# A change to a kernel

A Trainium2 kernel in Tile for eight cores. Each change is traced through the code before it is run; then its result is given, and at the end why.

## The inputs

From the reference program:

~~~python
D_MODEL = 2048
BATCH = 1
SEQ = 256
DEPTH = 1
D_MIX = D_MODEL
D_CONF = D_MIX // 2
D_SC = D_MIX - D_CONF
CONF_KERNEL = 31
SC_KERNEL = 3
D_IN_PROJ = 2 * D_CONF + 3 * D_SC
PEER_HEADS = 8
N_KEYS = 128
N_EXPERTS = N_KEYS * N_KEYS
D_KEY = 256
D_HALF = D_KEY // 2
TOPK_HALF = 16
TOPK = 16
TOKEN_BLOCK = 128
LN_EPS = 1e-5
DEEPNORM_ALPHA = (2.0 * DEPTH) ** 0.25
DEEPNORM_BETA = (8.0 * DEPTH) ** -0.25
kernel_name = 'hybrid_conformer_shortconv_peer_layer'
_drawn_inputs = setup_float32
def setup_float32(seed: int = 0) -> dict:
    key = jax.random.key(0)
    ks = jax.random.split(key, 20)
    f32 = jnp.float32
    L = DEPTH
    def nrm(k, shape, scale):
        return jax.random.normal(k, shape, f32) * scale
    return {
        'x': jax.random.normal(ks[0], (BATCH, SEQ, D_MODEL), f32),
        'w_in': nrm(ks[1], (L, D_MODEL, D_IN_PROJ), D_MODEL ** -0.5),
        'b_in': nrm(ks[2], (L, D_IN_PROJ), 0.02),
        'conf_conv_w': nrm(ks[3], (L, CONF_KERNEL, D_CONF), CONF_KERNEL ** -0.5),
        'conf_conv_b': nrm(ks[4], (L, D_CONF), 0.02),
        'conf_ln_g': 1.0 + nrm(ks[5], (L, D_CONF), 0.02),
        'conf_ln_b': nrm(ks[6], (L, D_CONF), 0.02),
        'sc_conv_w': nrm(ks[7], (L, SC_KERNEL, D_SC), SC_KERNEL ** -0.5),
        'sc_conv_b': nrm(ks[8], (L, D_SC), 0.02),
        'w_out': nrm(ks[9], (L, D_MIX, D_MODEL), D_MIX ** -0.5 * DEEPNORM_BETA),
        'b_out': nrm(ks[10], (L, D_MODEL), 0.02),
        'ln1_g': 1.0 + nrm(ks[11], (L, D_MODEL), 0.02),
        'ln1_b': nrm(ks[12], (L, D_MODEL), 0.02),
        'w_q': nrm(ks[13], (L, D_MODEL, PEER_HEADS * D_KEY), D_MODEL ** -0.5),
        'sub_keys': nrm(ks[14], (L, PEER_HEADS, 2, N_KEYS, D_HALF), D_HALF ** -0.5),
        'peer_u': nrm(ks[15], (L, N_EXPERTS, D_MODEL), D_MODEL ** -0.5),
        'peer_v': nrm(ks[16], (L, N_EXPERTS, D_MODEL), DEEPNORM_BETA),
        'ln2_g': 1.0 + nrm(ks[17], (L, D_MODEL), 0.02),
        'ln2_b': nrm(ks[18], (L, D_MODEL), 0.02),
    }
def setup_float32(seed=0):
    import zlib
    import numpy as np
    out = dict(_drawn_inputs(seed))
    spreads = {}
    factors = {'conf_ln_g': 2.901, 'conf_ln_b': 3.508, 'sc_conv_b': 2.734, 'ln2_g': 2.826, 'ln2_b': 2.842}
    for name, (base, spread) in spreads.items():
        noise = np.random.default_rng([zlib.crc32(name.encode()), seed]).standard_normal(out[name].shape)
        drawn = base * np.exp(spread * noise) if base else spread * noise
        out[name] = __import__('jax').numpy.asarray(drawn.astype(out[name].dtype))
    for name, factor in factors.items():
        out[name] = (out[name] * factor).astype(out[name].dtype)
    return out
def setup_inputs():
    return {k: jnp.asarray(v).astype(jnp.bfloat16) for k, v in setup_float32(0).items()}
~~~

## The kernel

This version passes the check below. Parts that the changes do not touch are left out, as marked.

~~~python
import numpy as np
import ml_dtypes
import concourse.bass as bass
import concourse.tile as tile
from concourse import mybir
BF = mybir.dt.bfloat16
F16 = mybir.dt.float16
F32 = mybir.dt.float32
U32 = mybir.dt.uint32
AF = mybir.ActivationFunctionType
OP = mybir.AluOpType
AX = mybir.AxisListType
GROUPS = [list(range(8))]
ALL = ("core_a", "core_b", "hbm")
ALPHA = 2.0 ** 0.25
EPS = 1e-5
NEG = -3.0e38
def input_shard_spec():
    return {
        "conf_conv_w": (None, None, ALL),
        "conf_conv_b": (None, ALL),
        "sc_conv_w": (None, None, ALL),
        "sc_conv_b": (None, ALL),
        "w_out": (None, None, ALL),
        "b_out": (None, ALL),
        "w_q": (None, None, ALL),
        "sub_keys": (None, ALL, None, None, None),
        "peer_u": (None, ALL, None),
        "peer_v": (None, ALL, None),
    }
def _constants():
    c = np.zeros((128, 128 * 11), np.float32)
    c[:, 0:128] = np.eye(128)
    c[:, 128:256] = np.arange(128)[None, :]
    p = np.arange(128)
    for g in range(8):
        c[p, 256 + g * 128 + g * 16 + p % 16] = 1.0
    c[:, 1280:1408] = 0.125 * ((p[:, None] % 16) == (p[None, :] % 16))
    return c.astype(ml_dtypes.bfloat16)
def kernel(tc, ins, outs):
    nc = tc.nc
    out = outs[0]
    pid = nc.partition_id()
    pidv = nc.vector.partition_id()
    pidg = nc.gpsimd.partition_id()
    const_d = nc.inline_tensor(_constants())
    E = mybir.EngineType
    from contextlib import ExitStack
    with ExitStack() as st:
        per = st.enter_context(tc.sbuf_pool(name="per", bufs=1))
        ust = st.enter_context(tc.sbuf_pool(name="ust", bufs=5))
        utp = st.enter_context(tc.sbuf_pool(name="utp", bufs=16))
        pst = st.enter_context(tc.psum_pool(name="pst", bufs=2))
        psm = st.enter_context(tc.psum_pool(name="psm", bufs=5))
        psf = st.enter_context(tc.psum_pool(name="psf", bufs=1))
        st.enter_context(tc.manual_schedule(engines={E.PE, E.Activation, E.DVE, E.SP, E.Pool}))
        def gate(dma, trigger):
            tc.add_manual_dep(dma.ins, trigger.ins.name, mybir.DependencyInfo(mybir.DependencyClass.Sync, mybir.DependencyReason.DATA), reason="send first")
        cst = per.tile([128, 256], BF, name="cst")
        identb = cst[:, 0:128]
        iota = cst[:, 128:256]
        ident16 = per.tile([128, 128], F16, name="ident16")
        ones16 = per.tile([128, 128], F16, name="ones16")
        comb = per.tile([128, 128], F32, name="comb")
        vec = per.tile([128, 128], BF, name="vec")
        vecb = per.tile([128, 128], BF, name="vecb")
        vecT = per.tile([128, 48], F32, name="vecT")
        vecbT = per.tile([128, 52], F32, name="vecbT")
        keysT = per.tile([128, 2, 128], BF, name="keysT")
        r_mine = [per.tile([128, 258 + 8 * j], F16, name=f"r_mine{j}") for j in range(2)]
        r_all = [per.tile([128, 8, 258 + 8 * j], F16, name=f"r_all{j}") for j in range(2)]
        rt_mine = per.tile([128, 2, 260], F16, name="rt_mine")
        rt_all = per.tile([128, 2, 260], F16, name="rt_all")
        lnb = per.tile([128, 2, 256], F16, name="lnb")
        rstd_r = per.tile([128, 256], F16, name="rstd_r")
        mean_r = per.tile([128, 256], F32, name="mean_r")
        tiny = per.tile([128, 96], F32, name="tiny")
        qT = per.tile([128, 2, 256], F16, name="qT")
        s_sb = per.tile([128, 4, 128], F32, name="s_sb")
        dgp = st.enter_context(tc.sbuf_pool(name="dgp", bufs=2))
        wp = st.enter_context(tc.sbuf_pool(name="wp", bufs=3))
        p1 = tc.sbuf_pool(name="p1", bufs=1)
        ph1 = p1.__enter__()
        x_sb = ph1.tile([128, 2, 2048], BF, name="x_sb")
        xT = ph1.tile([128, 16, 256], BF, name="xT")
        win = ph1.tile([128, 5, 16, 128], BF, name="win")
        wout = ph1.tile([128, 16, 256], BF, name="wout")
        wq = ph1.tile([128, 16, 256], BF, name="wq")
        diag = ph1.tile([128, 34, 128], BF, name="diag")
        glu = ph1.tile([128, 288], F16, name="glu")
        scp = ph1.tile([128, 258], F16, name="scp")
        sg = ph1.tile([128, 256], F32, name="sg")
        cc_sb = ph1.tile([128, 256], F32, name="cc_sb")
        cs_sb = ph1.tile([128, 256], F32, name="cs_sb")
        sq = ph1.tile([128, 2, 256], BF, name="sq")
        a_mine = ph1.tile([128, 264], F16, name="a_mine")
        s_mine = ph1.tile([128, 256], F16, name="s_mine")
        a_all = ph1.tile([128, 8, 264], F16, name="a_all")
        s_all = ph1.tile([128, 8, 256], F16, name="s_all")
        a_n = ph1.tile([128, 8, 256], F16, name="a_n")
        yT = ph1.tile([128, 8, 256], F16, name="yT")
        keys = ph1.tile([128, 2, 128], BF, name="keys")
        r_tmp = ph1.tile([128, 2, 256], F16, name="r_tmp")
        xresg = ph1.tile([128, 2, 256], F32, name="xresg")
        xres = ph1.tile([128, 2, 256], F32, name="xres")
        ones32 = per.tile([128, 128], F32, name="ones32")
        dum = per.tile([128, 8], F32, name="dum")
        x = ins["x"]
        w_in = ins["w_in"]
        win_v = w_in[0].rearrange("(k p) (s c) -> p s k c", p=128, s=5)
        peer_u = ins["peer_u"][0].rearrange("(e p) d -> e p d", p=128)
        peer_v = ins["peer_v"][0].rearrange("(e p) d -> e p d", p=128)
        w_out_v = ins["w_out"][0].rearrange("(k p) c -> p k c", p=128)
        b_in = ins["b_in"][0].rearrange("(s c) -> s c", s=5)
        def load_win(s, lo, hi):
            return nc.sync.dma_start(out=win[:, s, lo:hi], in_=win_v[:, s, lo:hi, bass.ds(pid * 128, 128)])
        nc.vector.memset(ones16[:], 1.0)
        nc.vector.memset(vec[:], 0.0)
        nc.vector.memset(vecb[:], 0.0)
        nc.vector.memset(dum[:], 0.0)
        nc.scalar.dma_start(out=cst[:], in_=const_d[:, 0:256])
        nc.sync.dma_start(out=x_sb[:, 0, :], in_=x[0, 0:128, :])
        nc.sync.dma_start(out=vec[0:5, :], in_=b_in[:, bass.ds(pid * 128, 128)])
        nc.sync.dma_start(out=x_sb[:, 1, :], in_=x[0, 128:256, :])
        nc.scalar.dma_start(out=vec[5:36, :], in_=ins["conf_conv_w"][0])
        nc.scalar.dma_start(out=vec[36:37, :], in_=ins["conf_conv_b"][:, :])
        nc.gpsimd.dma_start(out=vec[37:40, :], in_=ins["sc_conv_w"][0])
        nc.gpsimd.dma_start(out=vec[40:41, :], in_=ins["sc_conv_b"][:, :])
        nc.gpsimd.dma_start(out=vec[41:43, :], in_=ins["b_out"][0].rearrange("(a c) -> a c", c=128))
        load_win(1, 0, 8)
        load_win(1, 8, 16)
        load_win(0, 0, 8)
        load_win(0, 8, 16)
        load_win(3, 0, 16)
        load_win(4, 0, 16)
        load_win(2, 0, 16)
        nc.gpsimd.dma_start(out=vecb[0:8, :], in_=ins["conf_ln_g"][0].rearrange("(a c) -> a c", c=128))
        nc.gpsimd.dma_start(out=vecb[8:16, :], in_=ins["conf_ln_b"][0].rearrange("(a c) -> a c", c=128))
        nc.gpsimd.dma_start(out=vecb[16:32, :], in_=ins["ln1_g"][0].rearrange("(a c) -> a c", c=128))
        nc.gpsimd.dma_start(out=vecb[32:48, :], in_=ins["ln1_b"][0].rearrange("(a c) -> a c", c=128))
        ln1_own = bass.ds(pid * 2, 2)
        nc.gpsimd.dma_start(out=vecb[48:50, :], in_=ins["ln1_g"][0].rearrange("(a c) -> a c", c=128)[ln1_own, :])
        nc.gpsimd.dma_start(out=vecb[50:52, :], in_=ins["ln1_b"][0].rearrange("(a c) -> a c", c=128)[ln1_own, :])
        nc.gpsimd.dma_start(out=keys[:], in_=ins["sub_keys"][0, 0].rearrange("h n c -> n h c"))
        nc.scalar.activation(dum[:, 0:1], dum[:, 1:2], AF.Sigmoid)
        nc.vector.tensor_copy(ident16[:], identb)
        mhalf = per.tile([128, 2], F32, name="mhalf")
        nc.vector.memset(mhalf[:], -0.5)
        nc.vector.memset(ones32[:], 1.0)
        ebase = per.tile([128, 16], F32, name="ebase")
        nc.vector.memset(ebase[:], float(np.e))
        nc.vector.memset(glu[:, 0:30], 0.0)
        nc.vector.memset(scp[:, 0:2], 0.0)
        pw = psf.tile([128, 128], F32, name="pr")
        def warm(n):
            for _ in range(n):
                nc.tensor.matmul(pw[:], lhsT=ones16[:], rhs=ones16[:], start=True, stop=True)
        warm(28)
        def x_transpose(tt, h):
            pt = pst.tile([128, 8, 128], BF, name="pt")
            for k in range(8):
                nc.tensor.transpose(pt[:, k], x_sb[:, tt, (h * 8 + k) * 128:(h * 8 + k + 1) * 128], identb)
            dst = xT[:, h * 8:(h + 1) * 8, tt * 128:(tt + 1) * 128]
            if h == 0:
                nc.vector.tensor_copy(dst, pt[:])
            else:
                nc.scalar.copy(dst, pt[:])
        x_transpose(0, 0)
        x_transpose(0, 1)
        x_transpose(1, 0)
        x_transpose(1, 1)
        pv = pst.tile([128, 128], BF, name="pt")
        nc.tensor.transpose(pv[:], vec[:], identb)
        nc.vector.tensor_copy(vecT[:], pv[:, 0:48])
        def col(i):
            return vecT[:, i:i + 1]
        def colb(i):
            return vecbT[:, i:i + 1]
        for k in range(31):
            if k < 26:
                nc.vector.tensor_scalar(diag[:, k], identb, col(5 + k), None, OP.mult)
            else:
                nc.scalar.activation(diag[:, k], identb, AF.Copy, scale=col(5 + k))
        hp = {}
        def in_proj(s, lo=0, hi=16):
            if lo == 0:
                hp[s] = psm.tile([128, 256], F32, name="mm")
            for k in range(lo, hi):
                nc.tensor.matmul(hp[s][:], lhsT=win[:, s, k, :], rhs=xT[:, k, :], start=(k == 0), stop=(k == 15))
        in_proj(1)
        nc.scalar.activation(sg[:], hp[1][:], AF.Sigmoid, bias=col(1))
        in_proj(0)
        nc.vector.scalar_tensor_tensor(glu[:, 30:286], hp[0][:], col(0), sg[:], OP.add, OP.mult)
        nc.scalar.activation(dum[:, 0:1], dum[:, 1:2], AF.Silu)
        for k in range(3):
            nc.vector.tensor_scalar(diag[:, 31 + k], identb, col(37 + k), None, OP.mult)
        for j in range(2):
            nc.vector.tensor_scalar(
                xres[:, j], xT[:, bass.ds(pidv * 2 + j, 1), :].rearrange("p a t -> p (a t)"), ALPHA, col(41 + j), OP.mult, OP.add
            )
        pc = psm.tile([128, 256], F32, name="mm")
        for k in range(31):
            nc.tensor.matmul(pc[:], lhsT=diag[:, k], rhs=glu[:, k:k + 256], start=(k == 0), stop=(k == 30))
        nc.scalar.activation(sq[:, 0], pc[:], AF.Square, bias=col(36))
        nc.vector.tensor_scalar(a_mine[:, 0:256], pc[:], col(36), None, OP.add)
        def send_stats(dst, v_list, q_list, n):
            ps = psm.tile([128, 4], F32, name="mm")
            m = len(v_list)
            for tt in range(2):
                for o, lst in ((0, v_list), (2, q_list)):
                    for j in range(m):
                        nc.tensor.matmul(ps[:, o + tt:o + tt + 1], lhsT=lst[j][:, tt * 128:(tt + 1) * 128], rhs=ones16[:, 0:1], start=(j == 0), stop=(j == m - 1))
            d32 = dst.bitcast(F32)
            nc.vector.tensor_scalar(d32[:, 0:2], ps[:, 0:2], 1.0 / n, None, OP.mult)
            nc.scalar.activation(d32[:, 2:4], ps[:, 2:4], AF.Copy, bias=EPS / 8, scale=1.0 / n)
        in_proj(3, 0, 4)
        send_stats(a_mine[:, 256:264], [a_mine[:, 0:256]], [sq[:, 0]], 1024)
        def bcast(cc, i, dst, src):
            return cc.remote_dma_broadcast_einops(dst[:].bitcast(U32), src[:].bitcast(U32), remote_sem=cc.sems[i], repeat="R p f -> S p R f")
        def ln_stats(every, off, base):
            t = tiny[:, base:base + 16]
            nc.vector.tensor_reduce(t[:, 0:4], every[:, :, off:off + 8].bitcast(F32).rearrange("p r s -> p s r"), AX.X, OP.add)
            for tt in range(2):
                nc.vector.scalar_tensor_tensor(t[:, 4 + tt:5 + tt], t[:, tt:tt + 1], t[:, tt:tt + 1], t[:, 2 + tt:3 + tt], OP.mult, OP.subtract)
            nc.vector.tensor_scalar(t[:, 4:6], t[:, 4:6], -1.0, EPS, OP.mult, OP.max)
            nc.gpsimd.tensor_tensor(t[:, 8:10], t[:, 4:6], mhalf[:], OP.pow)
        def diag_rows(dst, v, f32=False):
            dg = dgp.tile([128, 2, 128], F32 if f32 else F16, name="dg32" if f32 else "dg")
            one = ones32 if f32 else ones16
            for j in range(2):
                nc.vector.tensor_scalar(dg[:, j], ident16[:], v[:, j:j + 1], None, OP.mult)
            ps = psm.tile([128, 256], F32, name="mm")
            nc.tensor.matmul(ps[:], lhsT=one[:], rhs=dg[:].rearrange("p a b -> p (a b)"), start=True, stop=True)
            nc.scalar.copy(dst, ps[:])
        def ln_rows():
            t = tiny[:, 0:16]
            nc.vector.tensor_tensor(t[:, 10:12], t[:, 0:2], t[:, 8:10], OP.mult)
            diag_rows(lnb[:, 0, :], t[:, 8:10])
            diag_rows(lnb[:, 1, :], t[:, 10:12])
        un = {}
        def load_u(et):
            un[et] = ust.tile([128, 2048], BF, name="un")
            return nc.sync.dma_start(out=un[et][:], in_=peer_u[et])
        with tc.collective(replica_groups=GROUPS, shared_outs=[a_all[:], s_all[:]], sems=2) as cc:
            inc_a = bcast(cc, 0, a_all, a_mine)
            trig_a = cc.last_trigger
            gate(nc.sync.dma_start(out=wout[:, 8:16], in_=w_out_v[:, 8:16]), trig_a)
            nc.sync.dma_start(out=wout[:, 0:8], in_=w_out_v[:, 0:8])
            load_u(0)
            cc.wait_inc(cc.sems[0], inc_a, acquire=[a_all[:]])
            in_proj(3, 4, 16)
            pv2 = pst.tile([128, 128], BF, name="pt")
            nc.tensor.transpose(pv2[:], vecb[:], identb)
            nc.vector.tensor_copy(vecbT[:], pv2[:, 0:52])
            pk = pst.tile([128, 2, 128], BF, name="pt")
            for h in range(2):
                nc.tensor.transpose(pk[:, h], keys[:, h], identb)
            nc.vector.tensor_copy(keysT[:], pk[:])
            nc.scalar.activation(cc_sb[:], hp[3][:], AF.Identity, bias=col(3))
            in_proj(4)
            ln_stats(a_all, 256, 0)
            nc.vector.scalar_tensor_tensor(scp[:, 2:258], hp[4][:], col(4), cc_sb[:], OP.add, OP.mult)
            in_proj(2, 0, 6)
            ln_rows()
            in_proj(2, 6, 16)
            pc2 = psm.tile([128, 256], F32, name="mm")
            for k in range(3):
                nc.tensor.matmul(pc2[:], lhsT=diag[:, 31 + k], rhs=scp[:, k:k + 256], start=(k == 0), stop=(k == 2))
            for j in range(2):
                nc.gpsimd.tensor_scalar(xresg[:, j], xres[:, j], colb(48 + j), None, OP.mult)
                nc.gpsimd.tensor_copy(r_mine[j][:, 256:257], colb(48 + j))
                nc.gpsimd.tensor_copy(r_mine[j][:, 257:258], colb(50 + j))
            po = [psm.tile([128, 256], F32, name="mm") for _ in range(2)]
            def conf(hh):
                s8 = slice(hh * 2, hh * 2 + 2)
                nc.vector.tensor_tensor(a_n[:, s8], a_all[:, s8, 0:256], lnb[:, 0:1, :].to_broadcast([128, 2, 256]), OP.mult)
                nc.vector.tensor_tensor(a_n[:, s8], a_n[:, s8], lnb[:, 1:2, :].to_broadcast([128, 2, 256]), OP.subtract)
                if hh % 2 == 0:
                    for j in range(hh * 2, hh * 2 + 2):
                        nc.scalar.activation(yT[:, j], a_n[:, j], AF.Silu, bias=colb(8 + j), scale=colb(j))
                else:
                    for j in range(hh * 2, hh * 2 + 2):
                        nc.vector.tensor_scalar(a_n[:, j], a_n[:, j], colb(j), colb(8 + j), OP.mult, OP.add)
                    nc.scalar.activation(yT[:, s8], a_n[:, s8], AF.Silu)
                for k in range(hh * 2, hh * 2 + 2):
                    for j in range(2):
                        nc.tensor.matmul(po[j][:], lhsT=wout[:, k, j * 128:(j + 1) * 128], rhs=yT[:, k, :], start=(k == 0), stop=False)
            warm(6)
            conf(0)
            nc.scalar.activation(cs_sb[:], pc2[:], AF.Identity, bias=col(40))
            nc.vector.scalar_tensor_tensor(s_mine[:], hp[2][:], col(2), cs_sb[:], OP.add, OP.mult)
            inc_s = bcast(cc, 1, s_all, s_mine)
            trig_s = cc.last_trigger
            conf(1)
            cc.wait_inc(cc.sems[1], inc_s, acquire=[s_all[:]])
        UT = {}
        def transpose_u(et, engines):
            UT[et] = utp.tile([128, 16, 128], BF, name="ut")
            for h in range(2):
                pt = pst.tile([128, 8, 128], BF, name="pt")
                for k in range(8):
                    nc.tensor.transpose(pt[:, k], un[et][:, (h * 8 + k) * 128:(h * 8 + k + 1) * 128], identb)
                dst = UT[et][:, h * 8:(h + 1) * 8, :]
                if engines[h] == "v":
                    nc.vector.tensor_copy(dst, pt[:])
                else:
                    nc.scalar.copy(dst, pt[:])
        gate(load_u(1), trig_s)
        load_u(2)
        load_u(3)
        conf(2)
        conf(3)
        pst_ = psm.tile([128, 4], F32, name="mm")
        with tc.collective(replica_groups=GROUPS, shared_outs=[r_all[0][:], r_all[1][:]], sems=2) as cc:
            incs = []
            for j in range(2):
                for k in range(8):
                    nc.tensor.matmul(po[j][:], lhsT=wout[:, 8 + k, j * 128:(j + 1) * 128], rhs=s_all[:, k, :], start=False, stop=(k == 7))
            for j in range(2):
                if j == 0:
                    nc.vector.scalar_tensor_tensor(r_mine[j][:, 0:256], po[j][:], colb(48 + j), xresg[:, j], OP.mult, OP.add)
                nc.vector.tensor_tensor(r_tmp[:, j], po[j][:], xres[:, j], OP.add)
                nc.scalar.activation(sq[:, j], r_tmp[:, j], AF.Square)
                if j == 1:
                    nc.vector.scalar_tensor_tensor(r_mine[j][:, 0:256], po[j][:], colb(48 + j), xresg[:, j], OP.mult, OP.add)
                else:
                    incs.append(bcast(cc, j, r_all[j], r_mine[j]))
            send_stats(r_mine[1][:, 258:266], [r_tmp[:, 0], r_tmp[:, 1]], [sq[:, 0], sq[:, 1]], 2048)
            incs.append(bcast(cc, 1, r_all[1], r_mine[1]))
            trig_r = cc.last_trigger
            for j in range(2):
                cc.wait_inc(cc.sems[j], incs[j], acquire=[r_all[j][:]])
        gate(nc.sync.dma_start(out=wq[:], in_=ins["w_q"][0].rearrange("(k p) c -> p k c", p=128)), trig_r)
        load_u(4)
        nc.scalar.activation(dum[:, 0:1], dum[:, 1:2], AF.Gelu)
        prt = psf.tile([128, 2, 256], F16, name="pr")
        for tt in range(2):
            for j in range(2):
                nc.tensor.transpose(prt[:, tt, j * 128:(j + 1) * 128], r_tmp[:, j, tt * 128:(tt + 1) * 128], ident16[:])
        nc.scalar.copy(rt_mine[:, :, 0:256], prt[:])
        transpose_u(0, "vv")
        transpose_u(1, "av")
        transpose_u(2, "vv")
        ln_stats(r_all[1], 258, 16)
        transpose_u(3, "aa")
        mr = rt_mine[:, :, 256:260].bitcast(F32)
        def rk(k):
            return r_all[k % 2][:, k // 2, 0:258]
        def raw(lhs):
            ps = psm.tile([128, 258], F32, name="mm")
            for k in list(range(0, 16, 2)) + list(range(1, 16, 2)):
                nc.tensor.matmul(ps[:], lhsT=lhs(k), rhs=rk(k), start=(k == 0), stop=(k == 15))
            return ps
        gel = per.tile([128, 16, 256], F16, name="gel")
        last = {}
        def normed(ps):
            w = wp.tile([128, 256], F16, name="w")
            nc.vector.scalar_tensor_tensor(w[:], mean_r[:], ps[:, 256:257], ps[:, 0:256], OP.mult, OP.subtract)
            b = wp.tile([128, 1], F32, name="b")
            nc.vector.tensor_copy(b[:], ps[:, 257:258])
            nc.vector.tensor_tensor(w[:], w[:], rstd_r[:], OP.mult)
            return w, b[:]
        def expert_norm(et):
            w, bias = normed(pA.pop(et))
            last[et] = nc.scalar.activation(gel[:, et], w[:], AF.Gelu, bias=bias, scale=-1.0)
# ... lines 366 to 372 left out
        with tc.collective(replica_groups=GROUPS, shared_outs=[rt_all[:]], sems=1) as cc:
            inc = cc.remote_dma_broadcast_einops(
                rt_all[:].rearrange("p t f -> p (t f)").bitcast(U32), rt_mine[:].rearrange("p t f -> p (t f)").bitcast(U32),
                remote_sem=cc.sems[0], rearrange="R (S a) f -> S (R a) f")
            cc.wait_inc(cc.sems[0], inc, acquire=[rt_all[:]])
        expert_norm(0)
        expert_norm(1)
# ... lines 380 to 390 left out
        selm = p2.tile([128, 1152], BF, name="selm")
        g1 = p2.tile([128, 256], BF, name="g1")
        b1 = p2.tile([128, 256], BF, name="b1")
        g2 = p2.tile([128, 256], BF, name="g2")
        b2 = p2.tile([128, 256], BF, name="b2")
        for et in range(7, 11):
            load_u(et)
        for dst, src in ((g1, "ln1_g"), (b1, "ln1_b"), (g2, "ln2_g"), (b2, "ln2_b")):
# ... lines 399 to 401 left out
        pss = psm.tile([128, 4, 128], F32, name="mm")
        for tt in range(2):
# ... lines 404 to 407 left out
        top = p2.tile([128, 4, 16], F32, name="top")
        idx = p2.tile([128, 4, 16], U32, name="idx")
        rep = p2.tile([128, 2, 128], F32, name="rep")
        cand = p2.tile([128, 256], F32, name="cand")
        crep = p2.tile([128, 256], F32, name="crep")
        ctop = p2.tile([128, 2, 16], F32, name="ctop")
        cidx = p2.tile([128, 2, 16], U32, name="cidx")
        ge = p2.tile([128, 2, 16], F32, name="ge")
        sel = [p2.tile([128, 48], F16, name=f"sel{t}") for t in range(2)]
        selr = [p2.tile([16, 8, 48], F16, name=f"selr{t}") for t in range(2)]
        selc = p2.tile([16, 2, 3, 128], F16, name="selc")
        selT = [p2.tile([128, 3, 16], F32, name=f"selT{t}") for t in range(2)]
        ab = p2.tile([128, 2, 2, 16], U32, name="ab")
        abf = p2.tile([128, 2, 2, 16], F16, name="abf")
        idf = p2.tile([128, 4, 16], F16, name="idf")
        oh = p2.tile([128, 2, 16, 16], F16, name="oh")
        gsend = [p2.tile([128, 8, 16, 16], F16, name=f"gsend{t}") for t in range(2)]
        grecv = [p2.tile([128, 8, 16, 16], F16, name=f"grecv{t}") for t in range(2)]
        STEP = 1000.0
        zres = [p2.tile([128, 256], F16, name=f"zres{t}") for t in range(2)]
        def own_tokens():
            zt = p2.tile([128, 256], F32, name="zt")
            for tt in range(2):
                st2 = rt_all[:, tt, 256:260].bitcast(F32)
                nc.gpsimd.tensor_scalar(zt[:], rt_all[:, tt, 0:256], st2[:, 0:1], st2[:, 1:2], OP.subtract, OP.mult)
                nc.gpsimd.tensor_tensor(zt[:], zt[:], g1[:], OP.mult)
                nc.gpsimd.tensor_tensor(zt[:], zt[:], b1[:], OP.add)
                nc.gpsimd.tensor_scalar(zres[tt][:], zt[:], ALPHA, None, OP.mult)
        def top16(vals, tv, ti, scratch, cost):
            nc.vector.max(tv[:, 0:8], vals)
            yield cost
            nc.vector.max_index(ti[:, 0:8], tv[:, 0:8], vals)
            yield cost
            nc.vector.match_replace(scratch, tv[:, 0:8], vals, NEG)
            yield cost
            nc.vector.max(tv[:, 8:16], scratch)
            yield cost
            nc.vector.max_index(ti[:, 8:16], tv[:, 8:16], scratch)
            yield cost
        def topk(tt):
# ... lines 448 to 478 left out
            with tc.collective(replica_groups=GROUPS, shared_outs=[selr[tt][:]], sems=1) as cc:
                inc = cc.remote_dma_broadcast_einops(selr[tt][:], sel[tt][:], remote_sem=cc.sems[0], rearrange="R (S a) c -> S a R c")
                cc.wait_inc(cc.sems[0], inc, acquire=[selr[tt][:]])
            yield 0.5
        vts = {}
        def load_v(et, after):
            if et < 6:
                vts[et] = vst.tile([128, 2048], BF, name="vt")
            else:
                vts[et] = utp.tile([128, 2048], BF, name="vt2", tag="ut")
            gate(nc.sync.dma_start(out=vts[et][:], in_=peer_v[et]), last[after])
# ... lines 490 to 492 left out
        def flush():
            for f in deferred:
                f()
            deferred.clear()
        def pump(budget):
            for gen in background:
                while budget > 0:
                    c = next(gen, None)
                    if c is None or c == STEP:
                        break
                    budget -= c
        KS = list(range(0, 16, 2)) + list(range(1, 16, 2))
        def experts(et, budget):
            ps = psm.tile([128, 258], F32, name="mm")
            for n, k in enumerate(KS):
                nc.tensor.matmul(ps[:], lhsT=UT[et][:, k], rhs=rk(k), start=(n == 0), stop=(n == 15))
                if n == 7:
                    flush()
                    if et > 2:
                        expert_norm(et - 1)
                    pump(budget)
            pA[et] = ps
            flush()
            pump(budget)
        def step(et, budget=1.05):
            if et + 3 < 16:
                transpose_u(et + 3, "aa")
                if et + 8 < 16:
                    load_u(et + 8)
            experts(et, budget)
            for _ in range(vplan[et]):
                load_v(vnext[0], et - 2)
                vnext[0] += 1
        def selections(tt):
            nc.vector.tensor_copy(selc[:, tt].rearrange("p c (r k) -> p c r k", r=8), selr[tt][:].rearrange("p r (c k) -> p c r k", c=3))
            yield 0.2
            pq = psm.tile([128, 3, 16], F16, name="mm")
            def later():
                for c in range(3):
                    nc.tensor.transpose(pq[:, c], selc[:, tt, c], ident16[0:16, 0:16])
            deferred.append(later)
            yield STEP
            yield STEP
            nc.vector.tensor_copy(selT[tt][:], pq[:])
            yield 0.2
        def onehots(tt, q4):
            pairs = []
            for u in range(4):
                t = q4 * 4 + u
                e1 = ohp.tile([128, 128], F16, name="e1")
                e2 = ohp.tile([128, 128], F16, name="e2")
# ... lines 544 to 546 left out
            def later():
                ps = psm.tile([128, 4, 128], F32, name="mm")
                for u, (e1, e2) in enumerate(pairs):
                    nc.tensor.matmul(ps[:, u], lhsT=e2[:], rhs=e1[:], start=True, stop=True)
                nc.scalar.copy(
                    gsend[tt][:, :, :, q4 * 4:(q4 + 1) * 4].rearrange("p s i t -> p (s i) t"),
                    ps[:].rearrange("p t i -> p i t"))
            deferred.append(later)
            yield 1.4
        def chain(tt):
            yield from topk(tt)
            if tt == 0:
                own_tokens()
                for _ in range(3):
                    yield STEP
            while tt == 1 and hold[0]:
                yield STEP
            yield from selections(tt)
            for q4 in range(4):
                yield from onehots(tt, q4)
            deferred.append(lambda: g_exchange(tt))
        def g_exchange(tt):
            with tc.collective(replica_groups=GROUPS, shared_outs=[grecv[tt][:]], sems=1) as cc:
                inc = cc.remote_dma_broadcast_einops(
                    grecv[tt][:].rearrange("p r i t -> p r (i t)"), gsend[tt][:].rearrange("p r i t -> p r (i t)"),
                    remote_sem=cc.sems[0], rearrange="R p S f -> S p R f")
                cc.wait_inc(cc.sems[0], inc, acquire=[grecv[tt][:]])
        coef = gel
        def coefs(tt, lo, hi):
            for et in range(lo, hi):
                v = coef[:, et, tt * 128:(tt + 1) * 128].rearrange("p (r a) -> p r a", r=8)
                nc.vector.tensor_tensor(v, v, grecv[tt][:, :, et, :], OP.mult)
# ... lines 579 to 587 left out
        def residual(tt):
            nc.tensor.matmul(pfs[tt][:], lhsT=ident16[:], rhs=zres[tt][:], start=False, stop=False, skip_group_check=True)
        frs = {}
        def second(tt, c):
            ps = psm.tile([128, 512], F32, name="mm")
            for et in range(16):
                nc.tensor.matmul(ps[:], lhsT=coef[:, et, tt * 128:(tt + 1) * 128], rhs=vts[et][:, c * 512:(c + 1) * 512], start=(et == 0), stop=(et == 15))
            fs = p2r.tile([128, 512], F16, name="fs")
            fr = p2r.tile([128, 512], F16, name="fr")
            nc.scalar.copy(fs[:], ps[:])
            with tc.collective(replica_groups=GROUPS, shared_outs=[fr[:]], sems=1) as cc:
                inc = cc.remote_dma_broadcast_einops(fr[:], fs[:], remote_sem=cc.sems[0], rearrange="R (S a) f -> S (R a) f")
                cc.wait_inc(cc.sems[0], inc, acquire=[fr[:]])
            frs[tt, c] = fr
        def collect(tt, c):
            if c == 0:
                pfs[tt] = (psf if tt == 0 else psm).tile([128, 256], F32, name="pr" if tt == 0 else "mm")
            for h in range(2):
                g = 2 * c + h
                nc.tensor.matmul(pfs[tt][:], lhsT=selm[:, g * 128:(g + 1) * 128], rhs=frs[tt, c][:, h * 256:(h + 1) * 256], start=(g == 0), stop=(g == 7),
                                 skip_group_check=True)
        def final_stats(tt):
            pf = pfs[tt]
            t = tiny[:, 40 + tt * 16:56 + tt * 16]
            bs, mv = t[:, 0:6], t[:, 6:8]
            nc.vector.bn_stats(bs, pf[:])
            nc.vector.bn_aggr(mv, bs)
            nc.vector.scalar_tensor_tensor(mv[:, 1:2], mv[:, 0:1], mv[:, 0:1], mv[:, 1:2], OP.mult, OP.add)
        def final_norm(tt):
# ... lines 617 to 619 left out
            pcmb = psm.tile([128, 2], F32, name="mm")
# ... lines 621 to 627 left out
            z = p2.tile([128, 256], F32, name=f"z{tt}")
            nc.vector.scalar_tensor_tensor(z[:], pf[:], cm[:, 0:1], g2[:], OP.subtract, OP.mult)
            zo = p2.tile([128, 256], BF, name=f"zo{tt}")
            nc.vector.scalar_tensor_tensor(zo[:], z[:], rs, b2[:], OP.mult, OP.add)
            zall = p2.tile([128, 2048], BF, name=f"zall{tt}")
            with tc.collective(replica_groups=GROUPS, shared_outs=[zall[:]], sems=1) as cc:
                inc = cc.remote_dma_broadcast_einops(
                    zall[:].bitcast(U32), zo[:].bitcast(U32), remote_sem=cc.sems[0], repeat="R (c a) f -> S (R a) (c f)", sizes={"a": 16})
                cc.wait_inc(cc.sems[0], inc, acquire=[zall[:]])
            for h, eng in ((0, nc.sync), (1, nc.scalar)):
                eng.dma_start(out=out[0, tt * 128 + h * 64:tt * 128 + h * 64 + 64, :], in_=zall[h * 64:h * 64 + 64])
# ... lines 639 to 653 left out
        for _ in range(8):
# ... lines 655 to 673 left out
~~~

## The check

Each version is built for the chip and then run in the instruction-level simulator with its race detector on. The run must end, and the outputs must be finite and agree with the reference within bounds. A version can fail by a data race, a semaphore race, a deadlock, NaN or inf, wrong values, a read of memory that it has not written, or a refusal by the build. The simulator fills memory that was never written with NaN and refuses most reads of bytes that still belong to an earlier tile. Tile gives a tile its slot at its first write; tiles of one tag take their slots in the order in which the code first writes them, while other ready work may be reordered; a deadlock over slots is found when the kernel is built.

## Change 1, to the kernel above

~~~diff
--- before.py
+++ after.py
@@ -3,6 +3,8 @@
 import concourse.bass as bass
 import concourse.tile as tile
 from concourse import mybir
+from concourse.libnrt import PhysicalAddress
+from concourse.replica_groups import get_dma_mask_from_physical, logical_to_physical_core_id
 BF = mybir.dt.bfloat16
 F16 = mybir.dt.float16
 F32 = mybir.dt.float32
@@ -17,6 +19,7 @@
 NEG = -3.0e38
 def input_shard_spec():
     return {
+        "w_in": (None, "hbm", None),
         "conf_conv_w": (None, None, ALL),
         "conf_conv_b": (None, ALL),
         "sc_conv_w": (None, None, ALL),
@@ -42,7 +45,7 @@
     out = outs[0]
     pid = nc.partition_id()
     pidv = nc.vector.partition_id()
-    pidg = nc.gpsimd.partition_id()
+    pidt = nc.tensor.partition_id()
     const_d = nc.inline_tensor(_constants())
     E = mybir.EngineType
     from contextlib import ExitStack
@@ -81,9 +84,12 @@
         wp = st.enter_context(tc.sbuf_pool(name="wp", bufs=3))
         p1 = tc.sbuf_pool(name="p1", bufs=1)
         ph1 = p1.__enter__()
-        x_sb = ph1.tile([128, 2, 2048], BF, name="x_sb")
-        xT = ph1.tile([128, 16, 256], BF, name="xT")
-        win = ph1.tile([128, 5, 16, 128], BF, name="win")
+        x_sb = ph1.tile([128, 2, 1024], BF, name="x_sb")
+        x_own = ph1.tile([128, 2, 256], BF, name="x_own")
+        xT = ph1.tile([128, 8, 256], BF, name="xT")
+        win = ph1.tile([128, 5, 8, 256], BF, name="win")
+        part = ph1.tile([128, 5, 256], F16, name="part")
+        part_in = ph1.tile([128, 5, 256], F16, name="part_in")
         wout = ph1.tile([128, 16, 256], BF, name="wout")
         wq = ph1.tile([128, 16, 256], BF, name="wq")
         diag = ph1.tile([128, 34, 128], BF, name="diag")
@@ -112,28 +118,26 @@
         peer_v = ins["peer_v"][0].rearrange("(e p) d -> e p d", p=128)
         w_out_v = ins["w_out"][0].rearrange("(k p) c -> p k c", p=128)
         b_in = ins["b_in"][0].rearrange("(s c) -> s c", s=5)
-        def load_win(s, lo, hi):
-            return nc.sync.dma_start(out=win[:, s, lo:hi], in_=win_v[:, s, lo:hi, bass.ds(pid * 128, 128)])
+        def load_win(s, lo=0, hi=8):
+            return nc.sync.dma_start(out=win[:, s, lo:hi], in_=win_v[:, s, lo:hi, bass.ds((pid // 2) * 256, 256)])
+        x_half = bass.ds((pid % 2) * 1024, 1024)
         nc.vector.memset(ones16[:], 1.0)
         nc.vector.memset(vec[:], 0.0)
         nc.vector.memset(vecb[:], 0.0)
         nc.vector.memset(dum[:], 0.0)
         nc.scalar.dma_start(out=cst[:], in_=const_d[:, 0:256])
-        nc.sync.dma_start(out=x_sb[:, 0, :], in_=x[0, 0:128, :])
-        nc.sync.dma_start(out=vec[0:5, :], in_=b_in[:, bass.ds(pid * 128, 128)])
-        nc.sync.dma_start(out=x_sb[:, 1, :], in_=x[0, 128:256, :])
+        nc.sync.dma_start(out=x_sb[:, 0, :], in_=x[0, 0:128, x_half])
+        nc.sync.dma_start(out=x_sb[:, 1, :], in_=x[0, 128:256, x_half])
         nc.scalar.dma_start(out=vec[5:36, :], in_=ins["conf_conv_w"][0])
         nc.scalar.dma_start(out=vec[36:37, :], in_=ins["conf_conv_b"][:, :])
         nc.gpsimd.dma_start(out=vec[37:40, :], in_=ins["sc_conv_w"][0])
         nc.gpsimd.dma_start(out=vec[40:41, :], in_=ins["sc_conv_b"][:, :])
         nc.gpsimd.dma_start(out=vec[41:43, :], in_=ins["b_out"][0].rearrange("(a c) -> a c", c=128))
-        load_win(1, 0, 8)
-        load_win(1, 8, 16)
-        load_win(0, 0, 8)
-        load_win(0, 8, 16)
-        load_win(3, 0, 16)
-        load_win(4, 0, 16)
-        load_win(2, 0, 16)
+        load_win(1, 0, 4)
+        load_win(1, 4, 8)
+        load_win(0)
+        nc.sync.dma_start(out=vec[0:5, :], in_=b_in[:, bass.ds(pid * 128, 128)])
+        load_win(3)
         nc.gpsimd.dma_start(out=vecb[0:8, :], in_=ins["conf_ln_g"][0].rearrange("(a c) -> a c", c=128))
         nc.gpsimd.dma_start(out=vecb[8:16, :], in_=ins["conf_ln_b"][0].rearrange("(a c) -> a c", c=128))
         nc.gpsimd.dma_start(out=vecb[16:32, :], in_=ins["ln1_g"][0].rearrange("(a c) -> a c", c=128))
@@ -151,24 +155,20 @@
         nc.vector.memset(ebase[:], float(np.e))
         nc.vector.memset(glu[:, 0:30], 0.0)
         nc.vector.memset(scp[:, 0:2], 0.0)
-        pw = psf.tile([128, 128], F32, name="pr")
         def warm(n):
+            pw = psf.tile([128, 128], F32, name="pr")
             for _ in range(n):
                 nc.tensor.matmul(pw[:], lhsT=ones16[:], rhs=ones16[:], start=True, stop=True)
         warm(28)
-        def x_transpose(tt, h):
+        def x_transpose(tt):
             pt = pst.tile([128, 8, 128], BF, name="pt")
             for k in range(8):
-                nc.tensor.transpose(pt[:, k], x_sb[:, tt, (h * 8 + k) * 128:(h * 8 + k + 1) * 128], identb)
-            dst = xT[:, h * 8:(h + 1) * 8, tt * 128:(tt + 1) * 128]
-            if h == 0:
-                nc.vector.tensor_copy(dst, pt[:])
-            else:
-                nc.scalar.copy(dst, pt[:])
-        x_transpose(0, 0)
-        x_transpose(0, 1)
-        x_transpose(1, 0)
-        x_transpose(1, 1)
+                nc.tensor.transpose(pt[:, k], x_sb[:, tt, k * 128:(k + 1) * 128], identb)
+            dst = xT[:, :, tt * 128:(tt + 1) * 128]
+            nc.vector.tensor_copy(dst[:, 0:4], pt[:, 0:4])
+            nc.scalar.copy(dst[:, 4:8], pt[:, 4:8])
+        x_transpose(0)
+        x_transpose(1)
         pv = pst.tile([128, 128], BF, name="pt")
         nc.tensor.transpose(pv[:], vec[:], identb)
         nc.vector.tensor_copy(vecT[:], pv[:, 0:48])
@@ -182,23 +182,48 @@
             else:
                 nc.scalar.activation(diag[:, k], identb, AF.Copy, scale=col(5 + k))
         hp = {}
-        def in_proj(s, lo=0, hi=16):
-            if lo == 0:
-                hp[s] = psm.tile([128, 256], F32, name="mm")
-            for k in range(lo, hi):
-                nc.tensor.matmul(hp[s][:], lhsT=win[:, s, k, :], rhs=xT[:, k, :], start=(k == 0), stop=(k == 15))
-        in_proj(1)
-        nc.scalar.activation(sg[:], hp[1][:], AF.Sigmoid, bias=col(1))
-        in_proj(0)
-        nc.vector.scalar_tensor_tensor(glu[:, 30:286], hp[0][:], col(0), sg[:], OP.add, OP.mult)
+        def in_proj(s, peer):
+            if peer:
+                hp[s] = psm.tile([128, 2, 256], F32, name="mm")
+            off = ((pidt + 1) % 2) * 128 if peer else (pidt % 2) * 128
+            o = hp[s][:, 0 if peer else 1]
+            for k in range(8):
+                nc.tensor.matmul(o, lhsT=win[:, s, k, bass.ds(off, 128)], rhs=xT[:, k, :], start=(k == 0), stop=peer and k == 7)
+        def in_join(s):
+            nc.tensor.matmul(hp[s][:, 1], lhsT=ident16[:], rhs=part_in[:, s], start=False, stop=True)
+        def own(s):
+            return hp[s][:, 1]
+        front = tc.collective(replica_groups=GROUPS, shared_outs=[part_in[:], a_all[:], s_all[:]], sems=5)
+        cc = front.__enter__()
+        def send_parts(i, lo, hi):
+            for arm in tc.SwitchCoreId([E.Pool], n=128):
+                phys = logical_to_physical_core_id(arm.logical ^ 1, 0)
+                to = PhysicalAddress.from_phys(phys, node_id=0)
+                cc.remote_dma(
+                    part_in[:, lo:hi], part[:, lo:hi], remote_sem=cc.sems[i], pid=to.pnc, routing_id=to.rid,
+                    dma_engine_mask=get_dma_mask_from_physical(arm.pa.phys, phys))
+            cc.wait_inc(cc.sems[i], 16, acquire=[part_in[:, lo:hi]])
+        in_proj(1, True)
+        nc.scalar.copy(part[:, 1], hp[1][:, 0])
+        send_parts(0, 1, 2)
+        in_proj(0, True)
+        nc.scalar.copy(part[:, 0], hp[0][:, 0])
+        send_parts(1, 0, 1)
+        load_win(4)
+        load_win(2)
+        nc.sync.dma_start(out=x_own[:], in_=x[0, :, bass.ds(pid * 256, 256)].rearrange("(a p) c -> p a c", p=128))
+        nc.sync.dma_start(out=wout[:, 8:16], in_=w_out_v[:, 8:16])
+        nc.sync.dma_start(out=wout[:, 0:8], in_=w_out_v[:, 0:8])
+        in_proj(1, False)
+        in_join(1)
+        nc.scalar.activation(sg[:], own(1), AF.Sigmoid, bias=col(1))
+        in_proj(0, False)
+        in_join(0)
+        nc.vector.scalar_tensor_tensor(glu[:, 30:286], own(0), col(0), sg[:], OP.add, OP.mult)
         nc.scalar.activation(dum[:, 0:1], dum[:, 1:2], AF.Silu)
         for k in range(3):
             nc.vector.tensor_scalar(diag[:, 31 + k], identb, col(37 + k), None, OP.mult)
-        for j in range(2):
-            nc.vector.tensor_scalar(
-                xres[:, j], xT[:, bass.ds(pidv * 2 + j, 1), :].rearrange("p a t -> p (a t)"), ALPHA, col(41 + j), OP.mult, OP.add
-            )
-        pc = psm.tile([128, 256], F32, name="mm")
+        pc = psf.tile([128, 256], F32, name="pr")
         for k in range(31):
             nc.tensor.matmul(pc[:], lhsT=diag[:, k], rhs=glu[:, k:k + 256], start=(k == 0), stop=(k == 30))
         nc.scalar.activation(sq[:, 0], pc[:], AF.Square, bias=col(36))
@@ -213,8 +238,10 @@
             d32 = dst.bitcast(F32)
             nc.vector.tensor_scalar(d32[:, 0:2], ps[:, 0:2], 1.0 / n, None, OP.mult)
             nc.scalar.activation(d32[:, 2:4], ps[:, 2:4], AF.Copy, bias=EPS / 8, scale=1.0 / n)
-        in_proj(3, 0, 4)
-        send_stats(a_mine[:, 256:264], [a_mine[:, 0:256]], [sq[:, 0]], 1024)
+        for s in (3, 4, 2):
+            in_proj(s, True)
+            if s == 3:
+                send_stats(a_mine[:, 256:264], [a_mine[:, 0:256]], [sq[:, 0]], 1024)
         def bcast(cc, i, dst, src):
             return cc.remote_dma_broadcast_einops(dst[:].bitcast(U32), src[:].bitcast(U32), remote_sem=cc.sems[i], repeat="R p f -> S p R f")
         def ln_stats(every, off, base):
@@ -241,58 +268,65 @@
         def load_u(et):
             un[et] = ust.tile([128, 2048], BF, name="un")
             return nc.sync.dma_start(out=un[et][:], in_=peer_u[et])
-        with tc.collective(replica_groups=GROUPS, shared_outs=[a_all[:], s_all[:]], sems=2) as cc:
-            inc_a = bcast(cc, 0, a_all, a_mine)
-            trig_a = cc.last_trigger
-            gate(nc.sync.dma_start(out=wout[:, 8:16], in_=w_out_v[:, 8:16]), trig_a)
-            nc.sync.dma_start(out=wout[:, 0:8], in_=w_out_v[:, 0:8])
-            load_u(0)
-            cc.wait_inc(cc.sems[0], inc_a, acquire=[a_all[:]])
-            in_proj(3, 4, 16)
-            pv2 = pst.tile([128, 128], BF, name="pt")
-            nc.tensor.transpose(pv2[:], vecb[:], identb)
-            nc.vector.tensor_copy(vecbT[:], pv2[:, 0:52])
-            pk = pst.tile([128, 2, 128], BF, name="pt")
-            for h in range(2):
-                nc.tensor.transpose(pk[:, h], keys[:, h], identb)
-            nc.vector.tensor_copy(keysT[:], pk[:])
-            nc.scalar.activation(cc_sb[:], hp[3][:], AF.Identity, bias=col(3))
-            in_proj(4)
-            ln_stats(a_all, 256, 0)
-            nc.vector.scalar_tensor_tensor(scp[:, 2:258], hp[4][:], col(4), cc_sb[:], OP.add, OP.mult)
-            in_proj(2, 0, 6)
-            ln_rows()
-            in_proj(2, 6, 16)
-            pc2 = psm.tile([128, 256], F32, name="mm")
-            for k in range(3):
-                nc.tensor.matmul(pc2[:], lhsT=diag[:, 31 + k], rhs=scp[:, k:k + 256], start=(k == 0), stop=(k == 2))
-            for j in range(2):
-                nc.gpsimd.tensor_scalar(xresg[:, j], xres[:, j], colb(48 + j), None, OP.mult)
-                nc.gpsimd.tensor_copy(r_mine[j][:, 256:257], colb(48 + j))
-                nc.gpsimd.tensor_copy(r_mine[j][:, 257:258], colb(50 + j))
-            po = [psm.tile([128, 256], F32, name="mm") for _ in range(2)]
-            def conf(hh):
-                s8 = slice(hh * 2, hh * 2 + 2)
-                nc.vector.tensor_tensor(a_n[:, s8], a_all[:, s8, 0:256], lnb[:, 0:1, :].to_broadcast([128, 2, 256]), OP.mult)
-                nc.vector.tensor_tensor(a_n[:, s8], a_n[:, s8], lnb[:, 1:2, :].to_broadcast([128, 2, 256]), OP.subtract)
-                if hh % 2 == 0:
-                    for j in range(hh * 2, hh * 2 + 2):
-                        nc.scalar.activation(yT[:, j], a_n[:, j], AF.Silu, bias=colb(8 + j), scale=colb(j))
-                else:
-                    for j in range(hh * 2, hh * 2 + 2):
-                        nc.vector.tensor_scalar(a_n[:, j], a_n[:, j], colb(j), colb(8 + j), OP.mult, OP.add)
-                    nc.scalar.activation(yT[:, s8], a_n[:, s8], AF.Silu)
-                for k in range(hh * 2, hh * 2 + 2):
-                    for j in range(2):
-                        nc.tensor.matmul(po[j][:], lhsT=wout[:, k, j * 128:(j + 1) * 128], rhs=yT[:, k, :], start=(k == 0), stop=False)
-            warm(6)
-            conf(0)
-            nc.scalar.activation(cs_sb[:], pc2[:], AF.Identity, bias=col(40))
-            nc.vector.scalar_tensor_tensor(s_mine[:], hp[2][:], col(2), cs_sb[:], OP.add, OP.mult)
-            inc_s = bcast(cc, 1, s_all, s_mine)
-            trig_s = cc.last_trigger
-            conf(1)
-            cc.wait_inc(cc.sems[1], inc_s, acquire=[s_all[:]])
+        inc_a = bcast(cc, 3, a_all, a_mine)
+        trig_a = cc.last_trigger
+        for n, s in enumerate((3, 4, 2)):
+            (nc.scalar.copy if n != 1 else nc.vector.tensor_copy)(part[:, s], hp[s][:, 0])
+        send_parts(2, 2, 5)
+        load_u(0)
+        cc.wait_inc(cc.sems[3], inc_a, acquire=[a_all[:]])
+        for s in (3, 4, 2):
+            in_proj(s, False)
+        pv2 = pst.tile([128, 128], BF, name="pt")
+        nc.tensor.transpose(pv2[:], vecb[:], identb)
+        nc.vector.tensor_copy(vecbT[:], pv2[:, 0:52])
+        pk = pst.tile([128, 2, 128], BF, name="pt")
+        for h in range(2):
+            nc.tensor.transpose(pk[:, h], keys[:, h], identb)
+        nc.vector.tensor_copy(keysT[:], pk[:])
+        px = pst.tile([128, 2, 256], BF, name="pt")
+        for j in range(2):
+            for tt in range(2):
+                nc.tensor.transpose(px[:, j, tt * 128:(tt + 1) * 128], x_own[:, tt, j * 128:(j + 1) * 128], identb)
+        for j in range(2):
+            nc.vector.tensor_scalar(xres[:, j], px[:, j], ALPHA, col(41 + j), OP.mult, OP.add)
+        for s in (3, 4, 2):
+            in_join(s)
+        nc.scalar.activation(cc_sb[:], own(3), AF.Identity, bias=col(3))
+        nc.vector.scalar_tensor_tensor(scp[:, 2:258], own(4), col(4), cc_sb[:], OP.add, OP.mult)
+        ln_stats(a_all, 256, 0)
+        ln_rows()
+        pc2 = psm.tile([128, 256], F32, name="mm")
+        for k in range(3):
+            nc.tensor.matmul(pc2[:], lhsT=diag[:, 31 + k], rhs=scp[:, k:k + 256], start=(k == 0), stop=(k == 2))
+        for j in range(2):
+            nc.gpsimd.tensor_scalar(xresg[:, j], xres[:, j], colb(48 + j), None, OP.mult)
+            nc.gpsimd.tensor_copy(r_mine[j][:, 256:257], colb(48 + j))
+            nc.gpsimd.tensor_copy(r_mine[j][:, 257:258], colb(50 + j))
+        po = [psm.tile([128, 256], F32, name="mm") for _ in range(2)]
+        def conf(hh):
+            s8 = slice(hh * 2, hh * 2 + 2)
+            nc.vector.tensor_tensor(a_n[:, s8], a_all[:, s8, 0:256], lnb[:, 0:1, :].to_broadcast([128, 2, 256]), OP.mult)
+            nc.vector.tensor_tensor(a_n[:, s8], a_n[:, s8], lnb[:, 1:2, :].to_broadcast([128, 2, 256]), OP.subtract)
+            if hh % 2 == 0:
+                for j in range(hh * 2, hh * 2 + 2):
+                    nc.scalar.activation(yT[:, j], a_n[:, j], AF.Silu, bias=colb(8 + j), scale=colb(j))
+            else:
+                for j in range(hh * 2, hh * 2 + 2):
+                    nc.vector.tensor_scalar(a_n[:, j], a_n[:, j], colb(j), colb(8 + j), OP.mult, OP.add)
+                nc.scalar.activation(yT[:, s8], a_n[:, s8], AF.Silu)
+            for k in range(hh * 2, hh * 2 + 2):
+                for j in range(2):
+                    nc.tensor.matmul(po[j][:], lhsT=wout[:, k, j * 128:(j + 1) * 128], rhs=yT[:, k, :], start=(k == 0), stop=False)
+        warm(6)
+        conf(0)
+        nc.scalar.activation(cs_sb[:], pc2[:], AF.Identity, bias=col(40))
+        nc.vector.scalar_tensor_tensor(s_mine[:], own(2), col(2), cs_sb[:], OP.add, OP.mult)
+        inc_s = bcast(cc, 4, s_all, s_mine)
+        trig_s = cc.last_trigger
+        conf(1)
+        cc.wait_inc(cc.sems[4], inc_s, acquire=[s_all[:]])
+        front.__exit__(None, None, None)
         UT = {}
         def transpose_u(et, engines):
             UT[et] = utp.tile([128, 16, 128], BF, name="ut")
~~~

### Trace

1. The diff in order.
   - New imports.
   - `w_in` is sharded on "hbm" along its 2048 rows; `pidg` becomes `pidt`.
   - `x_sb`, `xT` halve; `win` becomes [128,5,8,256]; `x_own`, `part`, `part_in` are new.
   - Loads take the row half `pid % 2` and the column block `pid // 2`; the `vec[0:5]` load moves later.
   - `pw` is allocated inside `warm`; `x_transpose` splits one PSUM bank between DVE and ACT.
   - `in_proj` makes a peer half and an own half in one "mm" bank; `in_join` adds `part_in`.
   - `front` is one collective with 5 semaphores; `send_parts` is a point-to-point send.
   - `pc` moves to tag "pr"; `xres` comes from `px`.
   - The gate on `wout` goes; the a and s broadcasts use sems 3 and 4.

2. Indices. Does each core pair the same rows of x and `w_in`? The `w_in` shard has 1024 rows, so `(k p)` gives k=8, which fits `win`. `ALL` is ordered core_a, core_b, hbm, so the last axis is taken as `pid % 2`, and `x_half = (pid % 2) * 1024` matches. Core 5 has columns 512..767 of each 1024-wide section and rows 1024..2047. Its own columns 640..767 lie at offset `(5 % 2)*128 = 128`; the peer's, 512..639, at `((5+1) % 2)*128 = 0`. Core 4 owns 512..639 at offset 0. For pid 7 the block starts at 768 and ends at 1024, in bounds. The partials complement each other.

3. Who writes `part_in`? The sender writes `part[:, lo:hi]` to `part_in[:, lo:hi]` on `arm.logical ^ 1`: core 4 to 5 and 5 to 4. The ranges 1:2, 0:1 and 2:5 cover s=0..4. Each `part[:, s]` is written from `hp[s][:, 0]`, the peer half, before its send: 1, then 0, then 3, 4, 2. `in_join(s)` multiplies by `ident16`, so it adds `part_in[:, s]` unchanged in fp16. Values are of order one, so fp16 partials cost little accuracy.

4. Semaphores. Three sends use sems 0, 1, 2, each waited at 16 once; the broadcasts use 3 and 4; `sems=5` covers them. The Trainium skill's DMA page says a DMA counts 16 in full only when all data has landed, and warns against two transfers in flight sharing one semaphore. Here each of the three sends has its own. All three destinations are in `shared_outs`, so entering `front` covers them as the single collective did for two. Only one arm of `SwitchCoreId` runs on a core, so 16 is the whole sum.

5. PSUM accumulation in one bank. `[128,2,256]` F32 is 2048 bytes, one bank. The peer group starts at k=0 and stops at k=7 in columns 0..255; the own group starts later in columns 256..511. Does its start spoil the peer half? The skill's PSUM page says the first matmul clears written-bits over the bank and not data, and the peer group is already closed. The own group stays open (`stop` False) until `in_join` with `start=False`, and nothing else starts a group in that bank. Its bits are set by the eight own matmuls, so the join adds.

6. Collision in that bank: `part[:, 1]` is copied by ACT from half 0, and `in_proj(1, False)` then writes half 1. The copy is traced first, and Tile orders two engines on one bank of a tensor, so the PE waits. The same holds for `part[:, 4]`, copied on DVE. In `x_transpose`, DVE reads `pt[:, 0:4]` and ACT `pt[:, 4:8]`, one 2 KiB bank; reads against reads collide by that page, but this pair is ordered by the same tracking.

7. Slots of "mm", 5 in number. Write order: hp1, hp0, hp3, stats `ps`, hp4, hp2. hp2 is the sixth and needs a slot freed: hp1 ends with the Sigmoid, which stands before it and needs only `in_join(1)`. The two `diag_rows` tiles find the slots of hp0, `ps`, hp3 and hp4 freed by `glu`, `d32`, `cc_sb` and `scp`, all earlier. At `po` the live tiles are hp2, `pc2`, po0, po1: four. No shortage.

8. Tag "pr", one slot: `pw`, `pc`, a second `pw`, `prt`. `pc` is last read by Square and the `a_mine` op, both long before `warm(6)`. The first `pw` is not used again, since `warm` now makes its own tile. Tag "pt", two slots: pv2, pk, px are each copied before the slot is needed again; `px` waits on the `vecbT` copy, which does not depend on `px`.

9. Could the cores wait in a circle? The PE stops at `in_join(1)` for the peer's send. That send needs the peer's `in_proj(1, True)` and ACT copy, both ahead of its own join. Sends 2:5 need the copies of hp3, hp4, hp2, whose peer matmuls come after `in_join(0)`, itself fed by the second send. On Pool the order is send 0, send 1, a, send 2; even if Pool holds each wait, the peer's matching send has the same place. No cycle.

10. `xres`: `x_own` holds tokens on partitions and columns `pid*256`..+255; four transposes give [channel, token] for j=0,1, which is the former `xT` block `pid*2+j`. One tensor input from PSUM on DVE is legal. `xresg` on Pool reads SBUF only.

11. Names and space. `x_sb` loses 4096 bytes, `xT` 4096; `x_own` adds 1024, the parts 2×2560; `win` stays 20480. The net is 2048 bytes less. `pidg` has no printed use; some lines are left out and are not guessed at. `trig_a` is now unused, `trig_s` is still set. The new `wout` loads write a fresh tile and are read in `conf` and in the later matmuls on `s_all`.

12. Early reads: `vec[0:5]` is loaded before the traced transpose `pv`, so it is awaited. `win` for s=4 and 2 is loaded before `in_proj(4, True)`. The dynamic slice of `win` on PE is a free-dimension offset of 0 or 128, within 256.

13. Weighing. No step ends in a fault. The riskiest access is `in_join`'s read of `part_in`, written by another core; `cc.wait_inc(cc.sems[i], 16, acquire=[part_in[:, lo:hi]])` closes it. What remains is the builder's handling of the 128-arm switch and the unseen lines. The forecast is a pass.

Verdict before the run: it passes the check (chance of passing: 73 in 100).

### Result

The version passed the check.

## Why change 1 passed

A near version deadlocked:

~~~text
concourse.bass_interp.DeadlockException: Deadlock detected!
Tile pr_613 (needed by I-614, InstMatmult from kernel.py::228) is waiting for a slot of tag 'pr' (without tag= or offset=, a tile's tag is its name) of pool 'psf' (bufs=1); all of that tag's slots are held by pr_216.
If the tiles on a line above must be live at the same time, raise bufs= for their tag or give some of them another tag.
Core 0, ins I-615, InstMatmult from kernel.py::228 deadlocked waiting for instruction I-614, InstMatmult from kernel.py::228 to start in instruction I-615
[cut]
~~~

From that version to this one:

~~~diff
--- before.py
+++ after.py
@@ -156,6 +156,6 @@
         nc.vector.memset(glu[:, 0:30], 0.0)
         nc.vector.memset(scp[:, 0:2], 0.0)
-        pw = psf.tile([128, 128], F32, name="pr")
         def warm(n):
+            pw = psf.tile([128, 128], F32, name="pr")
             for _ in range(n):
                 nc.tensor.matmul(pw[:], lhsT=ones16[:], rhs=ones16[:], start=True, stop=True)
~~~

The change puts the convolution's accumulator on the one-slot tag of pool `psf`: `pc = psf.tile([128, 256], F32, name="pr")`. That tag already served the warm-up matmuls, and `warm(6)` is called again after `pc` is written. The line that keeps this right is the `pw = psf.tile([128, 128], F32, name="pr")` moved inside `warm`: each call makes its own tile, so the order on the slot, in the printed lines, is first `pw`, `pc`, second `pw`, `prt`, and at the end `pfs[0]`. The first `pw` ends with `warm(28)`. `pc` is last read by the Square activation and the `a_mine` op, both before `warm(6)`. Each holder is finished before the next tile's first write.

In the near version one `pw`, made before `def warm`, serves both calls, so it lives until `warm(6)`. `pc` comes between and needs the only slot. The message fits: pr_613, needed by a matmul, waits for tag 'pr' of pool 'psf' (bufs=1), held by pr_216. The message does not name the variables, but counted from the diff's hunk headers line 228 is the matmul into `pc`, so pr_613 is `pc`; the only tile of the tag written before it is `pw`, so pr_216 is `pw`. The holder's last use stands behind the waiting matmul on the PE. The message shows the slot still held; the rule behind it is that Tile releases a tile only after all its accessors.

On a chip. No chip run of this version is shown, and a pass in the simulator leaves that open.

The trace in hindsight. The forecast was right. Step 8 decided it: it lists "`pw`, `pc`, a second `pw`, `prt`" and gives as the reason "`warm` now makes its own tile", the line that the near version lacks. Its list leaves out `pfs[0]`, which `collect` puts on the same tag after `prt`; that tile is first written long after `prt` is copied, so the verdict is not touched.

Step 6 holds at "this pair is ordered by the same tracking". The DVE and ACT copies of `pt` write the separate ranges `dst[:, 0:4]` and `dst[:, 4:8]`, and what orders them is the bank tracking, which serializes same-bank pairs of two engines within a tensor.

Step 9's "even if Pool holds each wait" was a guess: `wait_inc` executes nothing by default, which closes the doubt more simply. Step 2 took the sharding order from the order of the names in `ALL`; the pass settles it in the simulator.

To carry over. When a tile is moved onto a tag with one slot, list every tile of that tag in the order of first writes and check that each holder's last use, later helper calls included, comes before the next tile's first write.
